# Transformer block with state-space, attention and a 32-expert mixture

A Trainium2 kernel in Tile, and a series of changes to it. Each change is traced through the code, then its result is given.

The kernel normalises 256 tokens, runs a state-space branch and an attention branch, and joins them through an output projection into the residual `x_sb`. A router then picks experts; selection matrices built from slot numbers gather up to 32 tokens per expert, eight quads of four experts run on the tensor engine, and `scatter` adds their outputs to the residual. Tokens beyond the first 32 slots of an expert are handled by a dynamic loop in `overflow_rounds`, and a gated embedding and a final norm close the block. Weights and large activations share 23 slots of tag "pg", smaller tiles share six slots of tag "qt", and a slot returns once every access to its tile is done. DMAs issue from SP in code order, and dependencies between tile accesses order the engines.

## The inputs

The reference program's inputs, by name, type and shape:

~~~text
x: float32 [1, 256, 1024]
p: float32 [1, 1, 256, 256]
positions: int32 [1, 256]
attn_norm_w: float32 [1, 1024]
w_in: float32 [1, 1024, 7440]
conv_w: float32 [1, 4, 1280]
conv_b: float32 [1, 1280]
dt_bias: float32 [1, 16]
a_log: float32 [1, 16]
d_skip: float32 [1, 16]
ssd_norm_w: float32 [1, 1024]
w_ssd_out: float32 [1, 1024, 1024]
w_attn_out: float32 [1, 1024, 1024]
w_out: float32 [1, 1024, 1024]
moe_norm_w: float32 [1, 1024]
w_router_group: float32 [1, 1024, 4]
b_router_group: float32 [1, 4]
w_router_expert: float32 [1, 1024, 32]
b_router_expert: float32 [1, 32]
w_exp_gate: float32 [1, 4, 8, 1024, 256]
w_exp_up: float32 [1, 4, 8, 1024, 256]
w_exp_down: float32 [1, 4, 8, 256, 1024]
ple_norm_w: float32 [1, 1024]
w_ple: float32 [1, 256, 1024]
w_ple_gate: float32 [1, 1024, 1024]
final_norm_w: float32 [1024]
~~~

## The kernel

This version passes the check below. Parts that the changes do not touch are left out, as marked.

~~~python
from collections import deque
import numpy as np
import concourse.bass as bass
import concourse.tile as tile
from concourse import mybir
from concourse.bass import ds
F32 = mybir.dt.float32
F32R = mybir.dt.float32r
BF16 = mybir.dt.bfloat16
I32 = mybir.dt.int32
U32 = mybir.dt.uint32
AF = mybir.ActivationFunctionType
OP = mybir.AluOpType
AX = mybir.AxisListType
ET = mybir.EngineType
PSUM = bass.MemoryType.PSUM
DRAM = bass.MemoryType.DRAM
P = 128
D = 1024
S = 256
NT = S // P
NK = D // P
NE = 32
CAP = 32
PREFETCH = {117: 2, 133: 4, 149: 2, 153: 2, 161: 2, 165: 2}
SPLIT_AHEAD = 2
SPLIT_UNTIL = 28
LOAD_AHEAD = 4
LOAD_UNTIL = 24
NPRE = 16
FIRST = 1
NF1 = (3, 0)
NT1 = (5, 0)
SPLIT_FIRST = 60
PLE_AT = 84
NRING = 19
NROUND = S // CAP
MAXOV = 16
EPS = 1e-6
NPAGE = 23
NQUART = 6
BIG = -1.0e30
MAGIC = 12582912.0
IN_CHUNKS = (
    [("t0", 2304, 464), ("bc", 2048, 256), ("x0", 1024, 512), ("x1", 1536, 512)]
    + [(f"t{i}", 2304 + 464 + 448 * (i - 1), 448) for i in range(1, 6)]
    + [("t6", 5008, 384)]
    + [("z0", 0, 512), ("z1", 512, 512)]
    + [("gs0", 5392, 512), ("gs1", 5904, 512), ("ga0", 6416, 512), ("ga1", 6928, 512)]
)
CST = {}
_o = 0
for _n, _w in (("ident", 128), ("tris", 128), ("ones", 128), ("slot1", 32), ("io32", 32), ("gid", 32), ("io16", 16),
               ("eid", 1), ("r32", 8)):
    CST[_n] = (_o, _w)
    _o += _w
CSTW = _o
CSA = {}
# ... lines 59 to 62 left out
CSAW = _o
PAR = {}
# ... lines 65 to 69 left out
PARW = _o
# ... lines 71 to 83 left out
def split_row_blocks(w, cols):
    out = []
    for c0, cw in cols:
        for h in range(2):
            out.append(w[h * 512:(h + 1) * 512, c0:c0 + cw].reshape(4, P, cw).transpose(1, 0, 2).reshape(-1))
    return np.concatenate(out)
def feature_cols(v):
    return v.reshape(-1, P).T
def lay_out(a):
# ... lines 93 to 96 left out
    def put(n, v):
        m, d = (CST, c) if n in CST else (CSA, ca)
        d[:, m[n][0]:m[n][0] + m[n][1]] = v
    put("ident", np.eye(P))
    put("triu", i[:, None] <= i[None, :])
    put("tris", i[:, None] < i[None, :])
# ... lines 103 to 109 left out
    put("eid", i[:, None])
    put("r32", CAP * np.arange(1, 9))
    f = lambda n: np.asarray(a[n])[0]
    par = np.concatenate([
# ... lines 114 to 124 left out
    return {
# ... lines 126 to 132 left out
        "anw": f("attn_norm_w")[None],
        "fnw": np.asarray(a["final_norm_w"])[None],
        "wr": wr.reshape(P, NK, 36),
        "w_in": split_row_blocks(f("w_in"), [(c0, cw) for _, c0, cw in IN_CHUNKS]),
# ... lines 137 to 145 left out
def build(tc, nc, A, out):
    from contextlib import ExitStack
    with ExitStack() as ctx:
        ctx.enter_context(tc.manual_schedule(engines={ET.SP}))
        emit(ctx, tc, nc, A, out)
def emit(ctx, tc, nc, A, out):
    V, SC, PE, G, SP = nc.vector, nc.scalar, nc.tensor, nc.gpsimd, nc.sync
    kp = ctx.enter_context(tc.tile_pool(name="keep", bufs=1))
    sm = ctx.enter_context(tc.tile_pool(name="small", bufs=2))
    pgp = ctx.enter_context(tc.tile_pool(name="pages", bufs=NPAGE))
    qp = ctx.enter_context(tc.tile_pool(name="quarter", bufs=NQUART))
    psp = ctx.enter_context(tc.tile_pool(name="psum", bufs=1, space=PSUM))
    drp = ctx.enter_context(tc.tile_pool(name="dram", bufs=1, space=DRAM))
    def pg(shape, name, dt=F32):
        return pgp.tile([P] + shape, dt, tag="pg", name=name)
    def qt(shape, name, dt=F32):
        return qp.tile([P] + shape, dt, tag="qt", name=name)
    def acc(name, n=2):
        return [psp.tile([P, 512], F32, tag="acc", name=f"{name}_{i}", bufs=4) for i in range(n)]
    def ps1(shape, name, parts=P, dt=F32):
        return psp.tile([parts] + shape, dt, tag="s", name=name, bufs=2)
    def ps2(shape, name, parts=P, dt=F32):
        return psp.tile([parts] + shape, dt, tag="pt", name=name, bufs=1)
    def ps3(shape, name, parts=P):
        return psp.tile([parts] + shape, F32, tag="o", name=name, bufs=1)
    mm = lambda o, l, r, start, stop: PE.matmul(o, l, r, start=start, stop=stop, skip_group_check=True)
    def mmh(o, l, r, start, stop):
        with tc.high_priority(offset=FIRST):
            mm(o, l, r, start, stop)
    def late(f):
        return lambda *a, **k: tc.keep_in_program_order(f(*a, **k))
    cst = kp.tile([P, CSTW], F32, name="cst")
    par = kp.tile([P, PARW], F32, name="par")
    C = lambda n: cst[:, CST[n][0]:CST[n][0] + CST[n][1]]
    R = lambda n: par[:, PAR[n][0]:PAR[n][0] + PAR[n][1]]
    x_sb = pg([NT, D], "x_sb")
    early = pg([2048], "early")
    E_ = lambda n: early[:, CSA[n][0]:CSA[n][0] + CSA[n][1]]
    eo = [CSAW]
    def et(shape, parts=P):
        n = int(np.prod(shape))
        a = early[0:parts, eo[0]:eo[0] + n]
        eo[0] += n
        assert eo[0] <= 2048
        if len(shape) == 1:
            return a
        names = "abcd"[:len(shape)]
        return a.rearrange(f"p ({' '.join(names)}) -> p {' '.join(names)}", **dict(zip(names, shape)))
    xn = pg([NT, D], "xn")
    anb = pg([D], "anb")
    spread = lambda n: bass.AP(tensor=A[n].tensor, offset=A[n].offset, ap=[[0, P], [1, D]])
    SP.dma_start(x_sb[:, 0, :], A["x"][0:P, :])
    SP.dma_start(anb, spread("anw"))
    SP.dma_start(cst, A["cst"])
    SP.dma_start(par, A["par"])
    ident = C("ident")
    blocks = []
    off = 0
    for n, c0, cw in IN_CHUNKS:
        for h in range(2):
            blocks.append((n, h, "w_in", off, cw))
            off += P * 4 * cw
    for src in ("w_so", "w_ao"):
        for c in range(2):
            for h in range(2):
                blocks.append((f"{src}{c}", h, src, (c * 2 + h) * P * 2048, 512))
    for h in range(2):
        for c in range(2):
            blocks.append((f"w_o{c}", h, "w_o", (c * 2 + h) * P * 2048, 512))
    raws, his, los = {}, {}, {}
    def w_load(b):
        n, h, src, off, cw = blocks[b]
        t = pg([4, cw], f"wr{b}")
        raws[b] = t
        tf = t.rearrange("p k c -> p (k c)")
        for o, n in ((0, 2 * cw), (2 * cw, 2 * cw)) if b == 0 else ((0, 4 * cw),):
            SP.dma_start(tf[:, o:o + n], bass.AP(tensor=A[src].tensor, offset=A[src].offset + off + o,
                                                 ap=[[4 * cw, P], [1, n]]))
            if b == 0 and o == 0:
                SP.dma_start(x_sb[:, 1, :], A["x"][P:2 * P, :])
    def split(hi, lo, raw, pieces, scales=None):
        n = raw.shape[1]
        if scales is not None:
            for i in range(n):
                sc = scales[:, i:i + 1]
# ... lines 231 to 238 left out
    def w_split(b):
        cw = blocks[b][4]
        his[b], los[b] = pg([4, cw], f"wh{b}", F32R), pg([4, cw], f"wl{b}", F32R)
        with tc.high_priority(offset=SPLIT_FIRST if b > 2 else 1):
            split(his[b], los[b], raws.pop(b), 4 if b < 2 else 2)
    w_load(0)
    w_load(1)
    pos_i = kp.tile([P, NT], I32, name="pos_i")
    SP.dma_start(pos_i, A["pos"])
    rank_c = kp.tile([P, 2 * P], BF16, name="rank_c")
    SP.dma_start(rank_c, A["rank_c"])
    SP.dma_start(early[:, 0:CSAW], A["csa"])
    mhalf = kp.tile([P, 4], F32, name="mhalf")
    G.memset(mhalf, -0.5)
    def rms_inv(ss, n, scale, eps, name, E=V):
        v = sm.tile([P, n], F32, name="v" + name, tag="rv")
        r = sm.tile([P, n], F32, name="r" + name, tag="rr")
        E.tensor_scalar(v, ss, scale, eps, op0=OP.mult, op1=OP.add)
        G.tensor_tensor(r, v, mhalf[:, 0:n], op=OP.pow)
        return r
# ... lines 259 to 261 left out
    def norm_factor(t):
        ss = sm.tile([P, 1], F32, name=f"ss{t}", tag="ss")
        if t:
            for j in range(2):
                s = slice(512 * j, 512 * j + 512)
                G.tensor_tensor(xn[:, t, s], x_sb[:, t, s], anb[:, s], op=OP.mult)
        SC.activation(sq1 if t else xn[:, t, :], x_sb[:, t, :], AF.Square, accum_out=ss)
        inv1[t] = rms_inv(ss, 1, 1.0 / D, EPS, f"a{t}", G if t else V)
    def norm_transpose(t):
        ts_ = slice(t * P, (t + 1) * P)
        for j in range(2):
            s = slice(512 * j, 512 * j + 512)
            if t:
                SC.activation(xn[:, t, s], xn[:, t, s], AF.Copy, scale=inv1[t])
            else:
                V.scalar_tensor_tensor(xn[:, t, s], x_sb[:, t, s], inv1[t], anb[:, s], op0=OP.mult, op1=OP.mult)
        for j in range(2):
# ... lines 279 to 290 left out
    CW = lambda tap, f: cwh[:, tap * 10 + f:tap * 10 + f + 1]
    CB = lambda f: cwh[:, 40 + f:41 + f]
    trig = {}
    def emit_trig():
        W = NT * 32
# ... lines 296 to 301 left out
        posf = sm.tile([P, NT], F32, name="posf", tag="posf")
# ... lines 303 to 325 left out
    T = {}
# ... lines 327 to 366 left out
    def ensure(b, ahead=None):
        if ahead is None:
            ahead = SPLIT_AHEAD if b < SPLIT_UNTIL else 1
        while splitted[0] <= min(b + ahead, len(blocks) - 1):
            while loaded[0] <= min(splitted[0] + (LOAD_AHEAD if b < LOAD_UNTIL else 1), len(blocks) - 1):
                w_load(loaded[0])
                loaded[0] += 1
            w_split(splitted[0])
            splitted[0] += 1
    def conv_silu(ps, raw, u, f0, nf, name):
        for i in range(nf // 2):
            SC.copy(raw[:, 2 * i:2 * i + 2], ps[i])
        for f in range(nf):
            SC.activation(u[:, f, :], ps[f // 2][:, f % 2, :], AF.Identity, scale=CW(3, f0 + f), bias=CB(f0 + f))
        for f in range(nf):
            for d in (1, 2, 3):
                V.scalar_tensor_tensor(u[:, f, d:S], raw[:, f, 0:S - d], CW(3 - d, f0 + f), u[:, f, d:S],
                                       op0=OP.mult, op1=OP.add)
        SC.activation(raw, u, AF.Tanh)
        V.scalar_tensor_tensor(u, raw, 1.0, u, op0=OP.add, op1=OP.mult)
    def ev_bc():
        ssd_s = pg([4, 512], "ssd_s")
        T["ssd_s"] = ssd_s
        raw = ssd_s[:, 0].rearrange("p (f s) -> p f s", f=2)
        T["bc"] = ssd_s[:, 1].rearrange("p (f s) -> p f s", f=2)
        conv_silu(T.pop("ps_bc"), raw, T["bc"], 8, 2, "bc")
    def ev_x(c):
        if c == 0:
            T["xraw"] = pg([NK, S], "xraw")
            T["xs"] = pg([NK, S], "xsT")
        s = slice(4 * c, 4 * c + 4)
        conv_silu(T.pop(f"ps_x{c}"), T["xraw"][:, s], T["xs"][:, s], 4 * c, 4, f"x{c}")
        if c == 1:
            T.pop("xraw")
# ... lines 401 to 418 left out
    def ev_z(c):
        ps = T.pop(f"ps_z{c}")
        if c == 0:
            T["gz"] = pg([NK, S], "gz")
        for i in range(2):
            g = T["gz"][:, 4 * c + 2 * i:4 * c + 2 * i + 2]
            SC.activation(g, ps[i], AF.Tanh, scale=0.5)
            V.scalar_tensor_tensor(g, g, 1.0, ps[i], op0=OP.add, op1=OP.mult)
    def ev_g(n, c):
        ps = T.pop(f"ps_{n}{c}")
        if c == 0:
            T["t" + n] = pg([NK, S], "t" + n)
        for i in range(2):
            SC.activation(T["t" + n][:, 4 * c + 2 * i:4 * c + 2 * i + 2], ps[i], AF.Tanh, scale=0.5)
# ... lines 433 to 454 left out
    def ssd():
# ... lines 456 to 473 left out
        scr = drp.tile([16, NT, P], F32, name="scr")
        SP.dma_start(scr, acT)
        LT = []
# ... lines 477 to 506 left out
        XC = pg([NT, D], "XC")
# ... lines 508 to 551 left out
    def ssd_norm():
# ... lines 553 to 563 left out
        sc_ = sm.tile([P, 4], F32, name="ssqc", bufs=1)
# ... lines 565 to 606 left out
    def attention():
        qT, kT, v = T.pop("r0"), T.pop("r1"), T.pop(2)
        OT_hi, OT_lo = pg([NK, S], "OT_hi", F32R), pg([NK, S], "OT_lo", F32R)
        H = 16
        pexp, ptT, po = {}, {}, {}
        def scores(h):
# ... lines 613 to 616 left out
            m = sm.tile([P, 2], F32, name=f"m{h}", tag="m", bufs=3)
            sm_ = qt([3 * P], f"sm{h}")
            V.tensor_tensor_reduce(out=sm_[:, 0:P], in0=s[:, 0:P], in1=cm0, scale=1.0, scalar=-3.0e38, op0=OP.add, op1=OP.max, accum_out=m[:, 0:1])
            V.tensor_tensor_reduce(out=sm_[:, P:], in0=s[:, P:], in1=cm1, scale=1.0, scalar=-3.0e38, op0=OP.add, op1=OP.max, accum_out=m[:, 1:2])
            nm = sm.tile([P, 2], F32, name=f"nm{h}", tag="nm", bufs=3)
            V.tensor_scalar(nm, m, -0.125, None, op0=OP.mult)
            e = qt([3 * P], f"e{h}")
            su = sm.tile([P, 2], F32, name=f"su{h}", tag="su", bufs=3)
            SC.activation(e[:, 0:P], sm_[:, 0:P], AF.Exp, scale=0.125, bias=nm[:, 0:1], accum_out=su[:, 0:1])
            SC.activation(e[:, P:], sm_[:, P:], AF.Exp, scale=0.125, bias=nm[:, 1:2], accum_out=su[:, 1:2])
            V.reciprocal(su, su)
            V.tensor_scalar(e[:, 0:P], e[:, 0:P], su[:, 0:1], None, op0=OP.mult)
            V.tensor_scalar(e[:, P:], e[:, P:], su[:, 1:2], None, op0=OP.mult)
            pexp[h] = e
        def trans(h):
            e = pexp.pop(h)
            pt = ps2([3, P], f"eT{h}")
            for j in range(3):
                PE.transpose(pt[:, j, :], e[:, j * P:(j + 1) * P], ident)
            t = qt([3, P], f"eTs{h}")
            (SC.copy if h % 2 else V.tensor_copy)(t, pt)
            ptT[h] = t
        def pv(f):
            o = ps3([S], f"o{f}")
            for j in range(2):
                for hh in range(2):
                    h = 2 * f + hh
                    t = ptT[h].rearrange("p a b -> p (a b)")
                    r = (0, S) if j == 0 else (S, 3 * P)
                    mm(o[64 * hh:64 * hh + 64, j * P:S], v[:, j, 64 * h:64 * h + 64], t[:, r[0]:r[1]], j == 0, j == 1)
            for hh in range(2):
                ptT.pop(2 * f + hh)
            SC.copy(OT_hi[:, f, :], o)
            V.tensor_tensor(OT_lo[:, f, :], o, OT_hi[:, f, :].bitcast(F32), op=OP.subtract)
        for h in range(H + 3):
# ... lines 652 to 654 left out
            if 0 <= h - 1 < H:
                trans(h - 1)
                yield
            if h >= 3 and h % 2:
                pv((h - 3) // 2)
                yield
        T["OT_hi"], T["OT_lo"] = OT_hi, OT_lo
    EW = {}
    nload = [0]
    def expert_load():
        i = nload[0]
        if i >= 3 * NE:
            return
        nload[0] += 1
        q, r = divmod(i, 12)
        e, w = 4 * q + r % 4, "gud"[r // 4]
        if w == "d":
            t = pg([2, D], f"wd{e}")
            SP.dma_start(t, A["w_d"][e].rearrange("(p c) d -> p c d", c=2))
        else:
            t = pg([NK, 256], f"w{w}{e}")
            SP.dma_start(t, A["w_" + w][e].rearrange("(p k) f -> p k f", k=NK))
        EW[w, e] = t
    sides = deque()
    def step(n=1):
        for _ in range(n):
            while sides:
                try:
                    next(sides[0])
                    break
                except StopIteration:
                    sides.popleft()
    step_no = [0]
    PRE = PREFETCH
    def run(gen, rate=1):
        for _ in gen:
            step(rate)
            step_no[0] += 1
            for _ in range(PRE.get(step_no[0], 0)):
                expert_load()
    b = 0
    T["dtv"] = kp.tile([P, NT, 16], F32, name="dtv")
    for n, c0, cw in IN_CHUNKS:
        if n[0] == "t":
            run(tm_chunk(b, cw, "ps_" + n))
            if n == "t0":
                xn = anb = None
                start.__exit__(None, None, None)
        else:
            run(fm_chunk(b, cw // P, hT_hi, hT_lo, "ps_" + n))
        b += 2
# ... lines 706 to 723 left out
        elif n[0] == "z":
            ev_z(int(n[1]))
            if n == "z1":
                sides.appendleft(ssd_norm())
        else:
            ev_g(n[:2], int(n[2]))
    hT_hi = hT_lo = None
    for c in range(2):
        run(fm_chunk(b, 4, T["yn_hi"], T["yn_lo"], f"ps_so{c}"))
        b += 2
        for i, ps in enumerate(T.pop(f"ps_so{c}")):
            o = T["tgs"][:, 4 * c + 2 * i:4 * c + 2 * i + 2]
            V.scalar_tensor_tensor(o, o, 1.0, ps, op0=OP.add, op1=OP.mult)
# ... lines 737 to 740 left out
    for c in range(2):
        run(fm_chunk(b, 4, T["OT_hi"], T["OT_lo"], f"ps_ao{c}"))
        b += 2
        ta, ts_ = T["tga"], T["tgs"]
        for i, ps in enumerate(T.pop(f"ps_ao{c}")):
            s = slice(4 * c + 2 * i, 4 * c + 2 * i + 2)
            V.scalar_tensor_tensor(ta[:, s], ta[:, s], 1.0, ps, op0=OP.add, op1=OP.mult)
# ... lines 748 to 750 left out
    for n in ("tga", "tgs", "OT_hi", "OT_lo"):
        T.pop(n)
    wrw = qt([NK, 64], "wrw")
    G.memset(wrw, 0.0)
    SP.dma_start(wrw[:, :, 0:36], A["wr"])
# ... lines 756 to 758 left out
    def out_proj():
        for h, c, t in [(h, c, t) for h in range(2) for c in range(2) for t in range(NT)]:
            bb = b + 2 * h + c
            ensure(bb)
            hi, lo = his[bb], los[bb]
            for k4 in range(4):
                k = 4 * h + k4
                o = pso(t, c)
                ts_ = slice(t * P, (t + 1) * P)
                mm(o, mT_hi[:, k, ts_], hi[:, k4, :], k == 0, False)
                mm(o, mT_hi[:, k, ts_], lo[:, k4, :], False, False)
                mm(o, mT_lo[:, k, ts_], hi[:, k4, :], False, k == NK - 1)
                if k4 % 2:
                    yield
            if t == NT - 1:
# ... lines 774 to 777 left out
    lg = kp.tile([P, NT, 40], F32, name="lg")
    G.memset(lg[:, :, 4:8], BIG)
    mk = kp.tile([P, NT, NE], BF16, name="mk")
    comb = kp.tile([P, NT, NE], F32, name="comb")
    rk1 = kp.tile([P, NT, NE], F32, name="rk1")
    fac = kp.tile([P, NT, 2], F32, name="fac")
    xmT = pg([NK, S], "xmT")
    xm_hi, xm_lo = pg([NT, D], "xm_hi", F32R), pg([NT, D], "xm_lo", F32R)
    def tn(shape, name, dt=F32):
        return sm.tile([P] + shape, dt, name=name, tag=name.rstrip("01"), bufs=2)
    later, plgs, invm = [], [], []
    for t in range(NT):
        ts_ = slice(t * P, (t + 1) * P)
        ssm = tn([2], f"ssm{t}")
        plg = (ps2 if t else ps3)([64], f"plg{t}")
        for c in range(2):
            s = slice(512 * c, 512 * c + 512)
            V.scalar_tensor_tensor(x_sb[:, t, s], pso(t, c), 0.5, x_sb[:, t, s], op0=OP.mult, op1=OP.add)
            SC.activation(pso(t, c), x_sb[:, t, s], AF.Square, accum_out=ssm[:, c:c + 1])
            SC.copy(xm_hi[:, t, s], x_sb[:, t, s])
            V.tensor_tensor(xm_lo[:, t, s], x_sb[:, t, s], xm_hi[:, t, s].bitcast(F32), op=OP.subtract)
        for j in range(2):
            pt = ps1([4, P], f"xmT{t}{j}")
            for k4 in range(4):
                PE.transpose(pt[:, k4, :], x_sb[:, t, 4 * j + k4::NK], ident)
            (SC.copy if j else V.tensor_copy)(xmT[:, 4 * j:4 * j + 4, ts_], pt)
        for k in range(NK):
            mm(plg, xmT[:, k, ts_], wrw[:, k, :], k == 0, k == NK - 1)
# ... lines 806 to 811 left out
    for t in range(NT):
        plg, inv = plgs[t], invm[t]
        V.scalar_tensor_tensor(lg[:, t, 0:4], plg[:, 0:4], inv, R("br")[:, 0:4], op0=OP.mult, op1=OP.add)
        V.scalar_tensor_tensor(lg[:, t, 8:40], plg[:, 4:36], inv, R("br")[:, 4:36], op0=OP.mult, op1=OP.add)
        g8, gi = tn([8], f"g8{t}"), tn([8], f"gi{t}", U32)
        V.max(g8, lg[:, t, 0:8])
# ... lines 818 to 826 left out
        V.scalar_tensor_tensor(mk[:, t, :], C("io32"), ei[:, 1:2], oh1, op0=OP.is_equal, op1=OP.add)
        prk = (ps2 if t else ps3)([NE], f"prk{t}")
        if t:
            mm(prk, onesb, mk[:, 0, :], True, False)
        mm(prk, trisb, mk[:, t, :], t == 0, True)
        V.scalar_tensor_tensor(rk1[:, t, :], prk, 1.0, mk[:, t, :], op0=OP.add, op1=OP.mult)
        def combine(t=t, g8=g8, e8=e8, ei=ei, oh1=oh1):
            ng = tn([1], f"ng{t}")
            V.tensor_scalar(ng, g8[:, 0:1], -1.0, None, op0=OP.mult)
            ge, gs = tn([4], f"ge{t}"), tn([1], f"gs{t}")
            SC.activation(ge, lg[:, t, 0:4], AF.Exp, bias=ng, accum_out=gs)
            d2 = tn([1], f"dd{t}")
            V.tensor_tensor(d2, e8[:, 1:2], e8[:, 0:1], op=OP.subtract)
            SC.activation(d2, d2, AF.Exp)
            V.scalar_tensor_tensor(gs, d2, 1.0, gs, op0=OP.add, op1=OP.mult)
            w = tn([2], f"ww{t}")
            V.reciprocal(w[:, 0:1], gs)
            V.tensor_tensor(w[:, 1:2], d2, w[:, 0:1], op=OP.mult)
            oh2 = tn([NE], f"oh2{t}")
            V.tensor_tensor(oh2, mk[:, t, :], oh1, op=OP.subtract)
            V.tensor_scalar(oh2, oh2, w[:, 1:2], None, op0=OP.mult)
            V.scalar_tensor_tensor(comb[:, t, :], oh1, w[:, 0:1], oh2, op0=OP.mult, op1=OP.add)
        later.append(combine)
    plgs = None
    xmT = pso = psos = None
    def gather(dst, rhs_of, n, name):
        for j in range(4):
            pgt = acc(f"gat{name}{j}", 1)[0][:, 0:2 * n].rearrange("p (k n) -> p k n", k=2)
            for t in range(NT):
                for k2 in range(2):
                    for i, src in enumerate((xm_hi, xm_lo)):
                        mm(pgt[:, k2, :], src[:, t, 2 * j + k2::NK], rhs_of(t), t + k2 + i == 0,
                           t == NT - 1 and i == 1)
            for k2 in range(2):
                k = 2 * j + k2
                if j % 2:
                    SC.activation(dst[:, k, :], pgt[:, k2, :], AF.Copy, scale=R("mnw")[:, k:k + 1])
                else:
                    V.tensor_scalar(dst[:, k, :], pgt[:, k2, :], R("mnw")[:, k:k + 1], None, op0=OP.mult)
    def factors(sel, n, name):
        pf = ps3([2], "pf" + name, parts=n)
        for t in range(NT):
            mm(pf, sel(t).bitcast(F32), fac[:, t, :], t == 0, t == NT - 1)
        f = sm.tile([P, 2], F32, name="f" + name, tag="f", bufs=2)
        V.tensor_copy(f[0:n], pf)
        return f
    def hidden(pgu, f, n, name):
        hq = qt([512], "hq" + name)
        hd = hq[:, 0:256]
        SC.activation(hd[0:n], pgu[:, 0:256], AF.Tanh, scale=f[0:n, 0:1])
        V.scalar_tensor_tensor(hd[0:n], hd[0:n], 1.0, pgu[:, 0:256], op0=OP.add, op1=OP.mult)
        V.scalar_tensor_tensor(hd[0:n], hd[0:n], f[0:n, 1:2], pgu[:, 256:512], op0=OP.mult, op1=OP.mult)
        pt = ps2([2, n], "hdT" + name)
        for c in range(2):
            PE.transpose(pt[:, c, :], hd[0:n, c::2], ident[0:n, 0:n])
        hT = hq[:, 256:512].rearrange("p (c n) -> p c n", c=2)
        SC.copy(hT[:, :, 0:n], pt)
        return hT
    def weights_T(sq, n, name):
        pw = ps2([NT, P], "swT" + name, parts=n)
        for t in range(NT):
            PE.transpose(pw[:, t, :], sq[:, t * n:(t + 1) * n], ident)
        sw = sq[:, 256:512].rearrange("p (t n) -> p t n", t=NT)
        SC.copy(sw[0:n], pw)
        return sw
    def scatter(sw, y, n, name):
        for t in range(NT):
            for c, po in enumerate(acc(f"sca{name}{t}")):
                s = slice(512 * c, 512 * c + 512)
                mm(po, sw[0:n, t, :], y[c][0:n], True, True)
                V.tensor_tensor(x_sb[:, t, s], x_sb[:, t, s], po, op=OP.add)
    hTg = {}
    def gather_pair(q):
        g = pg([NK, 256], f"hTg{q}")
        sel = qt([NT, 8, CAP], f"sel{q}", F32R)
        for t in range(NT):
            V.tensor_tensor(sel[:, t], rk1[:, t, 4 * q:4 * q + 8, None].to_broadcast([P, 8, CAP]),
                            C("slot1")[:, None, :].to_broadcast([P, 8, CAP]), op=OP.is_equal)
        gather(g, lambda t: sel[:, t].rearrange("p e c -> p (e c)"), 256, str(q))
        hTg[q], hTg[q + 1] = (g, sel), (g, sel)
    def quad(q):
        if q % 2 == 0:
            gather_pair(q)
        g, sel = hTg.pop(q)
        sel = sel[:, :, 4 * (q % 2):4 * (q % 2) + 4, :]
        o0 = P * (q % 2)
        es = range(4 * q, 4 * q + 4)
        pgu = ps1([512], f"gu{q}")
        for i, w in enumerate("gu"):
            for k in range(NK):
                for j, e in enumerate(es):
                    mm(pgu[32 * j:32 * j + 32, 256 * i:256 * i + 256], g[:, k, o0 + 32 * j:o0 + 32 * j + 32],
                       EW[w, e][:, k, :], k == 0, k == NK - 1)
            for e in es:
                EW.pop((w, e))
            prefetch(4)
        sq = qt([512], f"selw{q}")
        for t in range(NT):
            V.tensor_tensor(sq[:, t * P:(t + 1) * P].rearrange("p (e c) -> p e c", e=4), sel[:, t].bitcast(F32),
                            comb[:, t, 4 * q:4 * q + 4, None].to_broadcast([P, 4, CAP]), op=OP.mult)
        sw = weights_T(sq, P, str(q))
        f = factors(lambda t: sel[:, t].rearrange("p e c -> p (e c)"), P, str(q))
        hT = hidden(pgu, f, P, str(q))
        py = acc(f"py{q}")
        for js in ((0, 1, 2, 3),) if q < 7 else ((0, 1, 2), (3,)):
            for c in range(2):
                for n in range(2):
                    for j in js:
                        mm(py[n][32 * j:32 * j + 32, :], hT[:, c, 32 * j:32 * j + 32],
                           EW["d", 4 * q + j][:, c, 512 * n:512 * n + 512], c == 0, c == 1)
        for e in es:
            EW.pop(("d", e))
        prefetch(4)
        y = [qt([512], f"ye{q}{c}") for c in range(2)]
        for c in range(2):
            (V.tensor_copy if c else SC.copy)(y[c], py[c])
        scatter(sw, y, P, str(q))
    PG_ORDER = [(0, 0), (0, 1), (1, 0), (1, 1)]
    pgraw, tail = [], {}
    def ple_load():
        tail["pin"] = qt([NT, 256], "pin")
        SP.dma_start(tail["pin"], A["p"].rearrange("(t p) f -> p t f", p=P))
        tail["wple"] = pg([2, D], "wple")
        SP.dma_start(tail["wple"], A["w_ple"].rearrange("(k p) d -> p k d", p=P))
    def ple_gate_load():
        for kh, c in PG_ORDER:
            raw = pg([4, 512], f"pgr{kh}{c}")
            SP.dma_start(raw.rearrange("p k c -> p (k c)"),
                         bass.AP(tensor=A["w_pg"].tensor, offset=A["w_pg"].offset + (2 * c + kh) * P * 2048,
                                 ap=[[2048, P], [1, 2048]]))
            pgraw.append(raw)
        tail["fnw"] = pg([D], "fnwb")
        SP.dma_start(tail["fnw"], spread("fnw"))
    def prefetch(n):
        for _ in range(n):
            if nload[0] < 3 * NE:
                expert_load()
                if nload[0] == PLE_AT:
                    ple_load()
                if nload[0] == 3 * NE:
                    ple_gate_load()
    def overflow_rounds():
        pc = ps3([NE], "ocount", parts=1)
        for t in range(NT):
            mm(pc, onesb[:, 0:1], mk[:, t, :], t == 0, t == NT - 1)
        more = qt([512], "omore")[0:1, 0:8 * NE].rearrange("p (e r) -> p e r", r=8)
        total = tn([1], "ototal")[0:1]
        V.tensor_tensor(more, pc[:, :, None].to_broadcast([1, NE, 8]),
                        C("r32")[0:1, None, :].to_broadcast([1, NE, 8]), op=OP.is_gt)
        V.tensor_reduce(total, more.rearrange("p e r -> p (e r)"), axis=AX.X, op=OP.add)
        nov_i = kp.tile([1, 1], I32, name="nov")
        V.tensor_copy(nov_i, total)
        nov = nc.values_load(nov_i, min_val=0, max_val=MAXOV - 1,
                             skip_runtime_bounds_check_because="512 choices fill at most 15 rounds beyond the first")
        with tc.For_i(0, nov, 1) as it:
            pc = ps2([1], "ocnt", parts=NE)
            for t in range(NT):
                mm(pc, mk[:, t, :], onesb[:, 0:1], t == 0, t == NT - 1)
            ind = tn([8], "oind")[0:NE]
            cnt = tn([1], "ocn")[0:NE]
            V.tensor_copy(cnt, pc)
            V.tensor_scalar(ind, C("r32")[0:NE], cnt, None, op0=OP.is_lt)
            ext = tn([1], "oext")[0:NE]
# ... lines 990 to 993 left out
            V.tensor_copy(base, pb)
            posr = tn([8], "opos")[0:NE]
            V.tensor_scalar(posr, C("io16")[0:NE, 0:8], base, None, op0=OP.add)
            oh = qt([512], "ooh")[0:NE, 0:8 * MAXOV].rearrange("p (r i) -> p r i", r=8)
            V.tensor_tensor(oh, C("io16")[0:NE, None, :].to_broadcast([NE, 8, MAXOV]),
                            posr[:, :, None].to_broadcast([NE, 8, MAXOV]), op=OP.is_equal)
            V.tensor_tensor(oh, oh, ind[:, :, None].to_broadcast([NE, 8, MAXOV]), op=OP.mult)
            rhs = tn([2 * MAXOV], "orhs")[0:NE]
            V.tensor_reduce(rhs[:, 0:MAXOV], oh.rearrange("p r i -> p i r"), axis=AX.X, op=OP.add)
            V.tensor_scalar(rhs[:, 0:MAXOV], rhs[:, 0:MAXOV], C("eid")[0:NE], None, op0=OP.mult)
            V.tensor_tensor(oh, oh, C("r32")[0:NE, :, None].to_broadcast([NE, 8, MAXOV]), op=OP.mult)
            V.tensor_reduce(rhs[:, MAXOV:2 * MAXOV], oh.rearrange("p r i -> p i r"), axis=AX.X, op=OP.add)
            pl = ps2([2 * MAXOV], "olist")
            mm(pl, C("ones")[0:NE, :], rhs, True, True)
            lst = kp.tile([P, 2 * MAXOV], F32, name="olst")
            V.tensor_copy(lst, pl)
            lsi = kp.tile([1, 2 * MAXOV], I32, name="olsi")
            V.tensor_copy(lsi, pl[0:1, :])
            e = nc.values_load(lsi[0:1, ds(it, 1)], engines=[ET.SP, ET.DVE], min_val=0, max_val=NE - 1,
                               skip_runtime_bounds_check_because="an index of an expert")
            ow = pg([2048], "ow")
            wgu, wd = ow.rearrange("p (k f) -> p k f", k=NK), ow.rearrange("p (c d) -> p c d", c=2)
            cur = sm.tile([P, NT, 2], F32, name="ocur", bufs=1)
            off = sm.tile([P, 1], F32, name="ooff", bufs=1)
            V.tensor_copy(off, lst[:, ds(it + MAXOV, 1)])
            V.tensor_copy(cur[:, :, 0:1], rk1[:, :, ds(e, 1)])
            V.tensor_copy(cur[:, :, 1:2], comb[:, :, ds(e, 1)])
            so = sm.tile([P, NT, CAP], F32R, name="oso", bufs=1)
            sow = qt([512], "osow")
            slots = sm.tile([P, CAP], F32, name="oslt", bufs=1)
            V.tensor_scalar(slots, C("slot1"), off, None, op0=OP.add)
            for t in range(NT):
                V.tensor_scalar(so[:, t], slots, cur[:, t, 0:1], None, op0=OP.is_equal)
                V.tensor_scalar(sow[:, t * CAP:(t + 1) * CAP], so[:, t].bitcast(F32), cur[:, t, 1:2], None, op0=OP.mult)
            g = qt([NK, CAP], "ohTg")
            gather(g, lambda t: so[:, t], CAP, "o")
            pgu = ps1([512], "guo", parts=CAP)
            for i, w in enumerate(("w_g", "w_u")):
                SP.dma_start(wgu, A[w][ds(e, 1)].rearrange("a (p k) f -> p (a k) f", k=NK))
                for k in range(NK):
                    mm(pgu[:, 256 * i:256 * i + 256], g[:, k, :], wgu[:, k, :], k == 0, k == NK - 1)
            SP.dma_start(wd, A["w_d"][ds(e, 1)].rearrange("a (p c) d -> p (a c) d", c=2))
            sw = weights_T(sow, CAP, "o")
            f = factors(lambda t: so[:, t], CAP, "o")
            hT = hidden(pgu, f, CAP, "o")
            y = [qt([512], f"yo{c}") for c in range(2)]
            for n in range(2):
                s = slice(512 * n, 512 * n + 512)
                py = ps1([512], f"pyo{n}", parts=CAP)
                for c in range(2):
                    mm(py, hT[:, c, 0:CAP], wd[:, c, s], c == 0, c == 1)
                SC.copy(y[n][0:CAP], py)
            scatter(sw, y, CAP, "o")
    prefetch(NPRE - nload[0])
    while later:
        later.pop(0)()
    overflow_rounds()
    prefetch(NRING - nload[0])
    for q in range(7):
        quad(q)
    pin, wple = tail["pin"], tail.pop("wple")
    ppt = ps2([2, S], "ppT")
    for k in range(2):
        for t in range(NT):
            PE.transpose(ppt[:, k, t * P:(t + 1) * P], pin[:, t, k * P:(k + 1) * P], ident)
    pT = qt([2, S], "pT")
    SC.copy(pT, ppt)
    pe_ = pg([NT, D], "pemb")
    for t in range(NT):
        for c in range(2):
# ... lines 1064 to 1067 left out
            SC.activation(pe_[:, t, s], pp, AF.Copy, scale=0.5)
    wple = None
    quad(7)
    x3_hi, x3_lo = pg([NK, S], "x3_hi", F32R), pg([NK, S], "x3_lo", F32R)
    inv3 = []
    junk = pg([NT, D], "junk3")
    for t in range(NT):
        ts_ = slice(t * P, (t + 1) * P)
        for j in range(2):
            pt = ps1([4, P], f"x3T{t}{j}")
            for k4 in range(4):
                k = 4 * j + k4
                PE.transpose(pt[:, k4, :], x_sb[:, t, k * P:(k + 1) * P], ident)
            ks = slice(4 * j, 4 * j + 4)
            SC.copy(x3_hi[:, ks, ts_], pt)
            V.tensor_tensor(x3_lo[:, ks, ts_], pt, x3_hi[:, ks, ts_].bitcast(F32), op=OP.subtract)
    gw = []
    for i, (kh, c) in enumerate(PG_ORDER):
        hi, lo = pg([4, 512], f"pgh{i}", F32R), pg([4, 512], f"pgl{i}", F32R)
        split(hi, lo, pgraw[i], 4, R("pnw")[:, 4 * kh:4 * kh + 4])
        gw.append((hi, lo))
    for t in range(NT):
        ss = tn([1], f"ss3{t}")
        SC.activation(junk[:, t, :], x_sb[:, t, :], AF.Square, accum_out=ss)
        inv = rms_inv(ss, 1, 1.0 / D, EPS, f"p{t}")
        hinv = tn([1], f"hinv{t}")
        V.tensor_scalar(hinv, inv, 0.5, None, op0=OP.mult)
        inv3.append(hinv)
    fnw = tail["fnw"]
    for t in range(NT):
        pgate = acc(f"pgate{t}")
        ts_ = slice(t * P, (t + 1) * P)
        for kh, c in PG_ORDER if t == 0 else sorted(PG_ORDER, key=lambda b: b[1]):
            hi, lo = gw[PG_ORDER.index((kh, c))]
            o = pgate[c]
            for k4 in range(4):
                k = 4 * kh + k4
                mm(o, x3_hi[:, k, ts_], hi[:, k4, :], k == 0, False)
                mm(o, x3_hi[:, k, ts_], lo[:, k4, :], False, False)
                mm(o, x3_lo[:, k, ts_], hi[:, k4, :], False, k == NK - 1)
        ss = tn([2], f"ssf{t}")
        fin = pg([2, D], f"fin{t}")
        for c in range(2):
            s = slice(512 * c, 512 * c + 512)
            th = fin[:, 0, s]
            SC.activation(th, pgate[c], AF.Tanh, scale=inv3[t])
            V.scalar_tensor_tensor(th, th, 1.0, pe_[:, t, s], op0=OP.add, op1=OP.mult)
            V.tensor_tensor(x_sb[:, t, s], x_sb[:, t, s], th, op=OP.add)
            SC.activation(th, x_sb[:, t, s], AF.Square, accum_out=ss[:, c:c + 1])
        st = tn([1], f"sst{t}")
        V.tensor_tensor(st, ss[:, 0:1], ss[:, 1:2], op=OP.add)
        inv = rms_inv(st, 1, 1.0 / D, EPS, f"f{t}")
        for c in range(2):
            s = slice(512 * c, 512 * c + 512)
            V.scalar_tensor_tensor(fin[:, 1, s], x_sb[:, t, s], inv, fnw[:, s], op0=OP.mult, op1=OP.mult)
            SP.dma_start(out[t * P:(t + 1) * P, s], fin[:, 1, s])
def kernel(**inputs):
    import concourse.bacc as bacc
    from concourse.bass_utils import run_bass_kernel_spmd
    nc = bacc.Bacc("TRN2", target_bir_lowering=False, num_devices=1)
    arrays = lay_out(inputs)
    aps = {n: nc.dram_tensor("in_" + n, v.shape, mybir.dt.from_np(v.dtype), kind="ExternalInput").ap()
           for n, v in arrays.items()}
    out = nc.dram_tensor("out", (S, D), F32, kind="ExternalOutput").ap()
    with tile.TileContext(nc, schedule_with_timeline_sim=True) as tc:
        build(tc, nc, aps, out)
    r = run_bass_kernel_spmd(nc, [{"in_" + n: np.ascontiguousarray(v) for n, v in arrays.items()}], core_ids=[0])
    return r.results[0]["out"].reshape(1, S, D)
~~~

## The check

Each version is built for the chip and then run in the instruction-level simulator with its race detector on. The run must end, and the outputs must be finite and agree with the reference within bounds. A version can fail by a data race (a PSUM bank conflict among them), a semaphore race, a deadlock, NaN or inf, wrong values, a read of memory that it has not written, or a refusal by the build. The simulator fills memory that was never written with NaN and refuses most reads of bytes that still belong to an earlier tile. Tile gives a tile its slot at its first write; tiles of one tag take their slots in the order in which the code first writes them, while other ready work may be reordered; a deadlock over slots is found when the kernel is built.

## Change 1, to the kernel above

~~~diff
--- before.py
+++ after.py
@@ -903,7 +903,15 @@
             V.tensor_tensor(sel[:, t], rk1[:, t, 4 * q:4 * q + 8, None].to_broadcast([P, 8, CAP]),
                             C("slot1")[:, None, :].to_broadcast([P, 8, CAP]), op=OP.is_equal)
         gather(g, lambda t: sel[:, t].rearrange("p e c -> p (e c)"), 256, str(q))
+        if q == 0:
+            xm_hi = xm_lo = None
+            y_sb = pg([NT, D], "y_sb")
+            for t in range(NT):
+                V.tensor_copy(y_sb[:, t], x_sb[:, t])
+            overflow_rounds()
+            prefetch(NRING - nload[0])
         hTg[q], hTg[q + 1] = (g, sel), (g, sel)
+    y_sb = None
     def quad(q):
         if q % 2 == 0:
             gather_pair(q)
@@ -974,6 +982,7 @@
         V.tensor_tensor(more, pc[:, :, None].to_broadcast([1, NE, 8]),
                         C("r32")[0:1, None, :].to_broadcast([1, NE, 8]), op=OP.is_gt)
         V.tensor_reduce(total, more.rearrange("p e r -> p (e r)"), axis=AX.X, op=OP.add)
+        more = None
         nov_i = kp.tile([1, 1], I32, name="nov")
         V.tensor_copy(nov_i, total)
         nov = nc.values_load(nov_i, min_val=0, max_val=MAXOV - 1,
~~~

This change copies `x_sb` into a new page `y_sb` inside `gather_pair` when `q == 0`, calls `overflow_rounds()` and `prefetch` there, keeps the existing calls before the quads, and drops `more` after its reduction. Two things are to be checked: whether each overflow round's output is added to `x_sb` exactly once, and whether the `qt` tiles alive during `overflow_rounds`, `sel` included, fit in `NQUART` slots.

`overflow_rounds()` still runs after the `later` closures and now runs again in `gather_pair(0)`. Each call loops `nov` times and its `scatter` adds into `x_sb`, so an overflow output enters twice whenever `nov` exceeds 0. In the second loop `sel` holds one of six `qt` slots while the body writes six `qt` tiles (`ooh`, `osow`, `ohTg`, `hqo`, `yo0`, `yo1`). Both faults need that second call, which comes after the copy into `y_sb`.

The copy needs a `pg` slot. The 19 prefetched weights, `x_sb`, `xm_hi`, `xm_lo` and `hTg0` hold all 23. `gather_pair` has no `nonlocal`, so `xm_hi = xm_lo = None` sets local names, and `gather` reads both tiles again for q = 2, 4 and 6.

The weights and `hTg0` are freed by quads 0 and 1, whose `gu` tiles have the tag "s" and so are first written after the new loop's `guo`. That loop's `ow` is a `pg` tile written after `y_sb`, and its `scatter` must wait until the copy has read `x_sb`. The copy waits for the quads, the quads for the loop, the loop for the copy.

Verdict: it deadlocks.

Result: the version deadlocked.

~~~text
DeadlockException: Deadlock detected!
Tile y_sb_3451 (needed by I-3452, InstTensorCopy from kernel.py::910) is waiting for a slot of tag 'pg' of pool 'pages' (bufs=23); all of that tag's slots are held by hTg0_3403, wd0_2820, wd1_2822, wd2_2946, wd3_2948, wg0_2194, wg1_2196, wg2_2508, wg3_2510, wg4_2982, wg5_2984, wg6_3182, wg7_3184, wu0_2512, wu1_2514, wu2_2750, wu3_2752, wu4_3397, wu5_3399, wu6_3401, x_sb_76, xm_hi_3065, xm_lo_3066.
If the tiles on a line above must be live at the same time, raise bufs= for their tag or give some of them another tag.
  line 1141, in kernel: with tile.TileContext(nc, schedule_with_timeline_sim=True) as tc:
~~~

## Change 2, to the kernel above

~~~diff
--- before.py
+++ after.py
@@ -27,18 +27,18 @@
 SPLIT_UNTIL = 28
 LOAD_AHEAD = 4
 LOAD_UNTIL = 24
-NPRE = 16
+NPRE = 19
 FIRST = 1
 NF1 = (3, 0)
 NT1 = (5, 0)
 SPLIT_FIRST = 60
 PLE_AT = 84
-NRING = 19
+NRING = 20
 NROUND = S // CAP
 MAXOV = 16
 EPS = 1e-6
 NPAGE = 23
-NQUART = 6
+NQUART = 5
 BIG = -1.0e30
 MAGIC = 12582912.0
 IN_CHUNKS = (
@@ -850,13 +850,15 @@
     plgs = None
     xmT = pso = psos = None
     def gather(dst, rhs_of, n, name):
+        whole = xm_lo is None
         for j in range(4):
             pgt = acc(f"gat{name}{j}", 1)[0][:, 0:2 * n].rearrange("p (k n) -> p k n", k=2)
             for t in range(NT):
                 for k2 in range(2):
-                    for i, src in enumerate((xm_hi, xm_lo)):
-                        mm(pgt[:, k2, :], src[:, t, 2 * j + k2::NK], rhs_of(t), t + k2 + i == 0,
-                           t == NT - 1 and i == 1)
+                    for i, src in enumerate((x_sb,) if whole else (xm_hi, xm_lo)):
+                        sel = rhs_of(t)
+                        mm(pgt[:, k2, :], src[:, t, 2 * j + k2::NK], sel.bitcast(F32) if whole else sel,
+                           t + k2 + i == 0, t == NT - 1 and (whole or i == 1))
             for k2 in range(2):
                 k = 2 * j + k2
                 if j % 2:
@@ -894,16 +896,25 @@
             for c, po in enumerate(acc(f"sca{name}{t}")):
                 s = slice(512 * c, 512 * c + 512)
                 mm(po, sw[0:n, t, :], y[c][0:n], True, True)
-                V.tensor_tensor(x_sb[:, t, s], x_sb[:, t, s], po, op=OP.add)
+                V.tensor_tensor(y_sb[:, t, s], y_sb[:, t, s], po, op=OP.add)
     hTg = {}
     def gather_pair(q):
+        nonlocal xm_hi, xm_lo, y_sb
         g = pg([NK, 256], f"hTg{q}")
-        sel = qt([NT, 8, CAP], f"sel{q}", F32R)
+        sel = sm.tile([P, NT, 8, CAP], F32R, name=f"sel{q}", tag="sel", bufs=1)
         for t in range(NT):
             V.tensor_tensor(sel[:, t], rk1[:, t, 4 * q:4 * q + 8, None].to_broadcast([P, 8, CAP]),
                             C("slot1")[:, None, :].to_broadcast([P, 8, CAP]), op=OP.is_equal)
         gather(g, lambda t: sel[:, t].rearrange("p e c -> p (e c)"), 256, str(q))
+        if q == 0:
+            xm_hi = xm_lo = None
+            y_sb = pg([NT, D], "y_sb")
+            for t in range(NT):
+                V.tensor_copy(y_sb[:, t], x_sb[:, t])
+            overflow_rounds()
+            prefetch(NRING - nload[0])
         hTg[q], hTg[q + 1] = (g, sel), (g, sel)
+    y_sb = None
     def quad(q):
         if q % 2 == 0:
             gather_pair(q)
@@ -974,6 +985,7 @@
         V.tensor_tensor(more, pc[:, :, None].to_broadcast([1, NE, 8]),
                         C("r32")[0:1, None, :].to_broadcast([1, NE, 8]), op=OP.is_gt)
         V.tensor_reduce(total, more.rearrange("p e r -> p (e r)"), axis=AX.X, op=OP.add)
+        more = None
         nov_i = kp.tile([1, 1], I32, name="nov")
         V.tensor_copy(nov_i, total)
         nov = nc.values_load(nov_i, min_val=0, max_val=MAXOV - 1,
@@ -1003,6 +1015,7 @@
             V.tensor_scalar(rhs[:, 0:MAXOV], rhs[:, 0:MAXOV], C("eid")[0:NE], None, op0=OP.mult)
             V.tensor_tensor(oh, oh, C("r32")[0:NE, :, None].to_broadcast([NE, 8, MAXOV]), op=OP.mult)
             V.tensor_reduce(rhs[:, MAXOV:2 * MAXOV], oh.rearrange("p r i -> p i r"), axis=AX.X, op=OP.add)
+            oh = None
             pl = ps2([2 * MAXOV], "olist")
             mm(pl, C("ones")[0:NE, :], rhs, True, True)
             lst = kp.tile([P, 2 * MAXOV], F32, name="olst")
@@ -1032,6 +1045,7 @@
                 SP.dma_start(wgu, A[w][ds(e, 1)].rearrange("a (p k) f -> p (a k) f", k=NK))
                 for k in range(NK):
                     mm(pgu[:, 256 * i:256 * i + 256], g[:, k, :], wgu[:, k, :], k == 0, k == NK - 1)
+            g = None
             SP.dma_start(wd, A["w_d"][ds(e, 1)].rearrange("a (p c) d -> p (a c) d", c=2))
             sw = weights_T(sow, CAP, "o")
             f = factors(lambda t: so[:, t], CAP, "o")
@@ -1047,8 +1061,6 @@
     prefetch(NPRE - nload[0])
     while later:
         later.pop(0)()
-    overflow_rounds()
-    prefetch(NRING - nload[0])
     for q in range(7):
         quad(q)
     pin, wple = tail["pin"], tail.pop("wple")
@@ -1077,7 +1089,7 @@
             pt = ps1([4, P], f"x3T{t}{j}")
             for k4 in range(4):
                 k = 4 * j + k4
-                PE.transpose(pt[:, k4, :], x_sb[:, t, k * P:(k + 1) * P], ident)
+                PE.transpose(pt[:, k4, :], y_sb[:, t, k * P:(k + 1) * P], ident)
             ks = slice(4 * j, 4 * j + 4)
             SC.copy(x3_hi[:, ks, ts_], pt)
             V.tensor_tensor(x3_lo[:, ks, ts_], pt, x3_hi[:, ks, ts_].bitcast(F32), op=OP.subtract)
@@ -1088,7 +1100,7 @@
         gw.append((hi, lo))
     for t in range(NT):
         ss = tn([1], f"ss3{t}")
-        SC.activation(junk[:, t, :], x_sb[:, t, :], AF.Square, accum_out=ss)
+        SC.activation(junk[:, t, :], y_sb[:, t, :], AF.Square, accum_out=ss)
         inv = rms_inv(ss, 1, 1.0 / D, EPS, f"p{t}")
         hinv = tn([1], f"hinv{t}")
         V.tensor_scalar(hinv, inv, 0.5, None, op0=OP.mult)
@@ -1112,14 +1124,14 @@
             th = fin[:, 0, s]
             SC.activation(th, pgate[c], AF.Tanh, scale=inv3[t])
             V.scalar_tensor_tensor(th, th, 1.0, pe_[:, t, s], op0=OP.add, op1=OP.mult)
-            V.tensor_tensor(x_sb[:, t, s], x_sb[:, t, s], th, op=OP.add)
-            SC.activation(th, x_sb[:, t, s], AF.Square, accum_out=ss[:, c:c + 1])
+            V.tensor_tensor(y_sb[:, t, s], y_sb[:, t, s], th, op=OP.add)
+            SC.activation(th, y_sb[:, t, s], AF.Square, accum_out=ss[:, c:c + 1])
         st = tn([1], f"sst{t}")
         V.tensor_tensor(st, ss[:, 0:1], ss[:, 1:2], op=OP.add)
         inv = rms_inv(st, 1, 1.0 / D, EPS, f"f{t}")
         for c in range(2):
             s = slice(512 * c, 512 * c + 512)
-            V.scalar_tensor_tensor(fin[:, 1, s], x_sb[:, t, s], inv, fnw[:, s], op0=OP.mult, op1=OP.mult)
+            V.scalar_tensor_tensor(fin[:, 1, s], y_sb[:, t, s], inv, fnw[:, s], op0=OP.mult, op1=OP.mult)
             SP.dma_start(out[t * P:(t + 1) * P, s], fin[:, 1, s])
 def kernel(**inputs):
     import concourse.bacc as bacc
~~~

This change accumulates expert outputs in a new `y_sb`, gathers from `x_sb` once `xm_hi` and `xm_lo` are dropped, moves `overflow_rounds` into `gather_pair`, and resizes the rings. Two things are to be checked: whether `x_sb` keeps its pre-expert values until the last `gather` reads it, and whether tiles alive together in tags `pg` and `qt` fit in `NPAGE` and `NQUART` slots.

`gather_pair` declares `nonlocal xm_hi, xm_lo, y_sb`, so after the first gather `whole` is true in the overflow rounds and for q = 2, 4 and 6, and these read `x_sb`. The copy into `y_sb` precedes every `scatter`, and `scatter` and the tail add to `y_sb`, not to `x_sb`. `x_sb` keeps its pre-expert values.

In `pg`, 19 weights, `x_sb`, `xm_hi`, `xm_lo` and `hTg0` make 23. The two halves then go, `y_sb` makes 22 and `ow` 23. After the loop, 20 weights, `x_sb`, `y_sb` and `hTg0` make 23. At `gather_pair(6)`, 20 weights, `wple`, `x_sb` and `y_sb` fill the ring, but a gather's four `pgt` tiles fit the four "acc" slots. Its matmuls finish without `hTg6`, and `x_sb`, now past its last read, yields the slot.

In `qt`, `sel` is gone and `more` is dead, so the loop finds all five slots free. Its six tiles fit, since `oh` is last read before `osow`, which depends on that reduction. In a quad, `selw`, `hq`, two `ye` tiles and later `pin` make five.

Verdict: it passes the check.

Result: the version passed the check.

## Change 3, to the kernel above

~~~diff
--- before.py
+++ after.py
@@ -33,12 +33,12 @@
 NT1 = (5, 0)
 SPLIT_FIRST = 60
 PLE_AT = 84
-NRING = 19
+NRING = 20
 NROUND = S // CAP
 MAXOV = 16
 EPS = 1e-6
 NPAGE = 23
-NQUART = 6
+NQUART = 5
 BIG = -1.0e30
 MAGIC = 12582912.0
 IN_CHUNKS = (
~~~

This change raises `NRING` from 19 to 20 and lowers `NQUART` from 6 to 5, leaving all other code as it was. Two things are to be checked: whether the `qt` tiles alive together in the loop of `overflow_rounds` and in `quad` fit in five slots, and whether the `pg` tiles alive when `gather_pair` first writes `hTg0` leave it a slot among `NPAGE`.

The loop body writes six `qt` tiles: `ooh`, `osow`, `ohTg`, `hqo`, `yo0`, `yo1`. No `qt` tile is held at its entry, because `more` was read into `total`, which sets the trip count. `oh` is last read by the reduction that `osow` depends on through `lst`, so its slot returns and five serve. In `quad`, `hq` is last read by the matmuls into `py`, which the second `ye` copy waits for, so `sel`, `selw`, two `ye` tiles and later `pin` make five. That place holds.

In `pg`, `prefetch(NPRE - nload[0])` brings the weights to 16, and after the loop `prefetch(NRING - nload[0])` brings them to 20: gate, up and down of experts 0 to 3, gate and up of experts 4 to 7. With `x_sb`, `xm_hi` and `xm_lo` that is 23, and all are written before `hTg0`, whose first write is the `V.tensor_scalar` in `gather`.

`hTg0` is the 24th. The gate and up weights are freed by matmuls that read `g`, which is `hTg0`; the down weights follow `hidden` of the same quad. `xm_hi` and `xm_lo` are read again for q = 2, 4 and 6, and `x_sb` to the end. Every release waits for `hTg0`, and `hTg0` waits for a release.

Verdict: it deadlocks.

Result: the version deadlocked.

~~~text
DeadlockException: Deadlock detected!
Tile hTg0_3405 (needed by I-3418, InstTensorScalarPtr from kernel.py::865) is waiting for a slot of tag 'pg' of pool 'pages' (bufs=23); all of that tag's slots are held by wd0_2820, wd1_2822, wd2_2946, wd3_2948, wg0_2194, wg1_2196, wg2_2508, wg3_2510, wg4_2982, wg5_2984, wg6_3182, wg7_3184, wu0_2512, wu1_2514, wu2_2750, wu3_2752, wu4_3397, wu5_3399, wu6_3401, wu7_3403, x_sb_76, xm_hi_3065, xm_lo_3066.
If the tiles on a line above must be live at the same time, raise bufs= for their tag or give some of them another tag.
  line 1132, in kernel: with tile.TileContext(nc, schedule_with_timeline_sim=True) as tc:
~~~

## Change 4, on top of change 2

~~~diff
--- before.py
+++ after.py
@@ -27,18 +27,18 @@
 SPLIT_UNTIL = 28
 LOAD_AHEAD = 4
 LOAD_UNTIL = 24
-NPRE = 19
+NPRE = 16
 FIRST = 1
 NF1 = (3, 0)
 NT1 = (5, 0)
 SPLIT_FIRST = 60
 PLE_AT = 84
-NRING = 20
+NRING = 19
 NROUND = S // CAP
 MAXOV = 16
 EPS = 1e-6
 NPAGE = 23
-NQUART = 5
+NQUART = 6
 BIG = -1.0e30
 MAGIC = 12582912.0
 IN_CHUNKS = (
@@ -901,7 +901,7 @@
     def gather_pair(q):
         nonlocal xm_hi, xm_lo, y_sb
         g = pg([NK, 256], f"hTg{q}")
-        sel = sm.tile([P, NT, 8, CAP], F32R, name=f"sel{q}", tag="sel", bufs=1)
+        sel = qt([NT, 8, CAP], f"sel{q}", F32R)
         for t in range(NT):
             V.tensor_tensor(sel[:, t], rk1[:, t, 4 * q:4 * q + 8, None].to_broadcast([P, 8, CAP]),
                             C("slot1")[:, None, :].to_broadcast([P, 8, CAP]), op=OP.is_equal)
@@ -985,7 +985,6 @@
         V.tensor_tensor(more, pc[:, :, None].to_broadcast([1, NE, 8]),
                         C("r32")[0:1, None, :].to_broadcast([1, NE, 8]), op=OP.is_gt)
         V.tensor_reduce(total, more.rearrange("p e r -> p (e r)"), axis=AX.X, op=OP.add)
-        more = None
         nov_i = kp.tile([1, 1], I32, name="nov")
         V.tensor_copy(nov_i, total)
         nov = nc.values_load(nov_i, min_val=0, max_val=MAXOV - 1,
@@ -1015,7 +1014,6 @@
             V.tensor_scalar(rhs[:, 0:MAXOV], rhs[:, 0:MAXOV], C("eid")[0:NE], None, op0=OP.mult)
             V.tensor_tensor(oh, oh, C("r32")[0:NE, :, None].to_broadcast([NE, 8, MAXOV]), op=OP.mult)
             V.tensor_reduce(rhs[:, MAXOV:2 * MAXOV], oh.rearrange("p r i -> p i r"), axis=AX.X, op=OP.add)
-            oh = None
             pl = ps2([2 * MAXOV], "olist")
             mm(pl, C("ones")[0:NE, :], rhs, True, True)
             lst = kp.tile([P, 2 * MAXOV], F32, name="olst")
@@ -1045,7 +1043,6 @@
                 SP.dma_start(wgu, A[w][ds(e, 1)].rearrange("a (p k) f -> p (a k) f", k=NK))
                 for k in range(NK):
                     mm(pgu[:, 256 * i:256 * i + 256], g[:, k, :], wgu[:, k, :], k == 0, k == NK - 1)
-            g = None
             SP.dma_start(wd, A["w_d"][ds(e, 1)].rearrange("a (p c) d -> p (a c) d", c=2))
             sw = weights_T(sow, CAP, "o")
             f = factors(lambda t: so[:, t], CAP, "o")
~~~

This change restores `NPRE`, `NRING` and `NQUART` to 16, 19 and 6, allocates `sel` from the `qt` ring again, and removes the lines that set `more`, `oh` and `g` to `None`. Two things are to be checked: whether `sel` and the `qt` tiles of `overflow_rounds` alive with it fit in six slots, and whether `ow` obtains a `pg` slot beside `x_sb`, `y_sb`, `hTg0` and the prefetched weights.

`sel` for q = 0 is written at the top of `gather_pair(0)` and read again in `quad(0)` and `quad(1)`, for `sq` and in `factors`. `overflow_rounds()` stands between, so `sel` holds one `qt` slot across the whole loop and five of six are free; `more` is dead by then. The body writes six `qt` tiles: `ooh`, `osow`, `ohTg`, `hqo`, `yo0`, `yo1`. A loop is scheduled as one unit and begins only when as many slots are free as its body uses. In a ring of six, each of the six tiles takes a slot of its own, so the body uses six.

For `pg`, `nonlocal` lets `xm_hi` and `xm_lo` go after the first gather. Sixteen weights, `x_sb`, `y_sb` and `hTg0` make 19, so `ow` has a slot.

The circle is in `qt`. The loop, whose first `qt` tile is `ooh`, waits for the sixth slot. That slot is held by `sel`, which is freed only after the reads in quads 0 and 1. Those reads write `selw` and `pf` tiles, of tags "qt" and "o", and the loop's tiles of both tags are written first, so the sixth slot never comes.

Verdict: it deadlocks.

Result: the version deadlocked.

~~~text
DeadlockException: Deadlock detected!
Tile ooh_3312 (needed by I-3285, BassTileLoopBlock from kernel.py::992) is waiting for a slot of tag 'qt' of pool 'quarter' (bufs=6); only 1 of that tag's slots is held (by sel0_3219), but this control-flow block can't start until as many are free as its body uses.
If the tiles on a line above must be live at the same time, raise bufs= for their tag or give some of them another tag.
  line 1141, in kernel: with tile.TileContext(nc, schedule_with_timeline_sim=True) as tc:
~~~

## Change 5, on top of change 2

This one passes the check and is taken as given; a later change starts from it.

~~~diff
--- before.py
+++ after.py
@@ -1015,7 +1015,6 @@
             V.tensor_scalar(rhs[:, 0:MAXOV], rhs[:, 0:MAXOV], C("eid")[0:NE], None, op0=OP.mult)
             V.tensor_tensor(oh, oh, C("r32")[0:NE, :, None].to_broadcast([NE, 8, MAXOV]), op=OP.mult)
             V.tensor_reduce(rhs[:, MAXOV:2 * MAXOV], oh.rearrange("p r i -> p i r"), axis=AX.X, op=OP.add)
-            oh = None
             pl = ps2([2 * MAXOV], "olist")
             mm(pl, C("ones")[0:NE, :], rhs, True, True)
             lst = kp.tile([P, 2 * MAXOV], F32, name="olst")
@@ -1045,7 +1044,6 @@
                 SP.dma_start(wgu, A[w][ds(e, 1)].rearrange("a (p k) f -> p (a k) f", k=NK))
                 for k in range(NK):
                     mm(pgu[:, 256 * i:256 * i + 256], g[:, k, :], wgu[:, k, :], k == 0, k == NK - 1)
-            g = None
             SP.dma_start(wd, A["w_d"][ds(e, 1)].rearrange("a (p c) d -> p (a c) d", c=2))
             sw = weights_T(sow, CAP, "o")
             f = factors(lambda t: so[:, t], CAP, "o")
~~~

## Change 6, on top of change 5

~~~diff
--- before.py
+++ after.py
@@ -27,18 +27,18 @@
 SPLIT_UNTIL = 28
 LOAD_AHEAD = 4
 LOAD_UNTIL = 24
-NPRE = 19
+NPRE = 16
 FIRST = 1
 NF1 = (3, 0)
 NT1 = (5, 0)
 SPLIT_FIRST = 60
 PLE_AT = 84
-NRING = 20
+NRING = 19
 NROUND = S // CAP
 MAXOV = 16
 EPS = 1e-6
 NPAGE = 23
-NQUART = 5
+NQUART = 6
 BIG = -1.0e30
 MAGIC = 12582912.0
 IN_CHUNKS = (
@@ -985,7 +985,6 @@
         V.tensor_tensor(more, pc[:, :, None].to_broadcast([1, NE, 8]),
                         C("r32")[0:1, None, :].to_broadcast([1, NE, 8]), op=OP.is_gt)
         V.tensor_reduce(total, more.rearrange("p e r -> p (e r)"), axis=AX.X, op=OP.add)
-        more = None
         nov_i = kp.tile([1, 1], I32, name="nov")
         V.tensor_copy(nov_i, total)
         nov = nc.values_load(nov_i, min_val=0, max_val=MAXOV - 1,
~~~

This change sets `NPRE`, `NRING` and `NQUART` to 16, 19 and 6 and removes `more = None` from `overflow_rounds`, while `sel` stays in the `small` pool. Two things are to be checked: whether `more` and the loop's `qt` tiles that are alive with it fit in six slots, and whether the `prefetch` counts load every expert tile before `quad` reads it from `EW`.

`more` is last read by the `V.tensor_reduce` into `total`. `total` becomes `nov_i`, and `nov` bounds the loop, so that read is done before the loop begins; a name left bound adds no access. The body writes six `qt` tiles: `ooh`, `osow`, `ohTg`, `hqo`, `yo0`, `yo1`. `sel` is in the `small` pool, so all six slots are free at entry. In a quad, `selw`, `hq`, two `ye` tiles and `pin` make five.

Loads go in index order, twelve per quad, and each quad calls `prefetch(4)` three times. Sixteen are issued first and 19 before quad 0 computes, so quad q starts with 19 + 12q issued and needs 12q + 12. Quad 6 starts at 91 and reaches 96, so quad 7 has all of its tiles. `wple` is issued when the count reaches 84 in quad 5, and the gate weights at 96 in quad 6, both before their readers.

The pages fit as well: 19 weights, `x_sb`, `y_sb` and one `hTg` make 22, and `wple` makes 23 at `gather_pair(6)`.

Verdict: it passes the check.

Result: the version passed the check.

## Change 7, on top of change 2

~~~diff
--- before.py
+++ after.py
@@ -1089,7 +1089,7 @@
             pt = ps1([4, P], f"x3T{t}{j}")
             for k4 in range(4):
                 k = 4 * j + k4
-                PE.transpose(pt[:, k4, :], y_sb[:, t, k * P:(k + 1) * P], ident)
+                PE.transpose(pt[:, k4, :], x_sb[:, t, k * P:(k + 1) * P], ident)
             ks = slice(4 * j, 4 * j + 4)
             SC.copy(x3_hi[:, ks, ts_], pt)
             V.tensor_tensor(x3_lo[:, ks, ts_], pt, x3_hi[:, ks, ts_].bitcast(F32), op=OP.subtract)
@@ -1100,7 +1100,7 @@
         gw.append((hi, lo))
     for t in range(NT):
         ss = tn([1], f"ss3{t}")
-        SC.activation(junk[:, t, :], y_sb[:, t, :], AF.Square, accum_out=ss)
+        SC.activation(junk[:, t, :], x_sb[:, t, :], AF.Square, accum_out=ss)
         inv = rms_inv(ss, 1, 1.0 / D, EPS, f"p{t}")
         hinv = tn([1], f"hinv{t}")
         V.tensor_scalar(hinv, inv, 0.5, None, op0=OP.mult)
~~~

This change makes the transposes that fill `x3_hi` and `x3_lo`, and the `Square` activation that feeds `inv3`, read `x_sb` instead of `y_sb`. Two things are to be checked: whether the tensor read there holds the residual with all expert outputs added, and whether the `pg` slots suffice for the tail's tiles with `x_sb` and `y_sb` alive until their last reads.

`scatter` adds every expert output to `y_sb`; after the copy in `gather_pair(0)` no expert output goes to `x_sb`. The transposes into `x3_hi` and `x3_lo` and the `Square` that gives `inv3` would therefore see the residual without the experts, and the gate would be wrong. That is a fault of values, and the build stops before any value is computed.

The new reads keep `x_sb` alive into the tail. Quad q starts with 20 + 12q weights loaded, so the first `prefetch(4)` of quad 5 reaches 84 and loads `wple`. At `gather_pair(6)`, 92 are loaded and 72 used. The 20 left are quad 6's twelve and quad 7's gate and up. With `wple`, `x_sb` and `y_sb` they hold all 23 `pg` slots.

`hTg6` is the 24th. The gate and up weights wait for matmuls that read `hTg6`, and the down weights for `hidden` behind them. `wple` is used after `ppt`, a tile of the one-slot tag "pt" that follows quad 6's `hdT`. `x_sb` is read by transposes into tiles of tag "s" that follow `gu7`, and `y_sb` by the `scatter` of quads 6 and 7. Each holder waits for `hTg6`.

Verdict: it deadlocks.

Result: the version deadlocked.

~~~text
DeadlockException: Deadlock detected!
Tile hTg6_4366 (needed by I-4375, InstTensorScalarPtr from kernel.py::867) is waiting for a slot of tag 'pg' of pool 'pages' (bufs=23); all of that tag's slots are held by wd24_4252, wd25_4254, wd26_4256, wd27_4258, wg24_4149, wg25_4151, wg26_4153, wg27_4155, wg28_4296, wg29_4298, wg30_4300, wg31_4302, wple_4262, wu24_4195, wu25_4197, wu26_4199, wu27_4201, wu28_4342, wu29_4344, wu30_4346, wu31_4348, x_sb_76, y_sb_3272.
If the tiles on a line above must be live at the same time, raise bufs= for their tag or give some of them another tag.
  line 1144, in kernel: with tile.TileContext(nc, schedule_with_timeline_sim=True) as tc:
~~~
